# A change to a kernel

A Trainium2 kernel in Tile. Each change is traced through the code before it is run; then its result is given, and at the end why.

## The inputs

From the reference program:

~~~python
D_MODEL = 1024
BATCH = 1
SEQ = 256
DEPTH = 2
N_MIXERS = 2
N_A = (DEPTH + 1) // 2
N_B = DEPTH // 2
SSM_EXPAND = 2
D_INNER = SSM_EXPAND * D_MODEL
SSM_HEAD_DIM = 64
SSM_HEADS = D_INNER // SSM_HEAD_DIM
SSM_GROUPS = 8
SSM_HPG = SSM_HEADS // SSM_GROUPS
SSM_STATE = 128
CONV_K = 4
CONV_DIM = D_INNER + 2 * SSM_GROUPS * SSM_STATE
SSM_IN_DIM = D_INNER + CONV_DIM + SSM_HEADS
NORM_GROUP = D_INNER // SSM_GROUPS
CHUNK = 128
DT_MIN = 0.001
DT_MAX = 0.1
MLA_HEADS = 16
Q_LORA = 384
KV_LORA = 256
QK_NOPE = 64
QK_ROPE = 32
V_DIM = 64
QK_DIM = QK_NOPE + QK_ROPE
MLA_IN_DIM = Q_LORA + KV_LORA + QK_ROPE
ROPE_THETA = 10000.0
Q_BLOCK = 128
D_FF = 2816
EPS = 1e-6
DEPTH_2 = 1
CHUNK_2 = 64
MLSTM_HEADS = 4
MLSTM_HD = D_MODEL // MLSTM_HEADS
MLSTM_W = MLSTM_HEADS * MLSTM_HD
DIFF_HEADS = 8
DIFF_HD = D_MODEL // (2 * DIFF_HEADS)
DIFF_W = DIFF_HEADS * 2 * DIFF_HD
RET_HEADS = 4
RET_HD = D_MODEL // RET_HEADS
RET_W = RET_HEADS * RET_HD
N_IN = sum(IN_SIZES)
def setup_inputs(seed=0):
    out = dict(first_inputs(seed))
    for name, value in second_inputs(seed + 1).items():
        if name != "x":
            out[name + "_2"] = value
    return out
def setup_inputs(seed=0):
    import zlib
    import numpy as np
    out = dict(_drawn_inputs(seed))
    spreads = {}
    factors = {'mla_q_a_norm': 6.337,
     'mla_q_norm': 6.525,
     'mla_k_norm': 6.452,
     'diff_lambda_2': 5.429,
     'diff_subln_2': 2.903}
    for name, (base, spread) in spreads.items():
        noise = np.random.default_rng([zlib.crc32(name.encode()), seed]).standard_normal(out[name].shape)
        drawn = base * np.exp(spread * noise) if base else spread * noise
        out[name] = __import__('jax').numpy.asarray(drawn.astype(out[name].dtype))
    for name, factor in factors.items():
        out[name] = (out[name] * factor).astype(out[name].dtype)
    return out
~~~

## The kernel

This version passes the check below. Parts that the changes do not touch are left out, as marked.

~~~python
import math
from contextlib import ExitStack
import numpy as np
import concourse.bacc as _bacc
import concourse.bass as bass
import concourse.tile as tile
from concourse import mybir
from concourse.bass_utils import run_bass_kernel_spmd as _run
F32 = mybir.dt.float32
F32R = mybir.dt.float32r
I32 = mybir.dt.int32
AF = mybir.ActivationFunctionType
ALU = mybir.AluOpType
AX = mybir.AxisListType
P = 128
S = 256
NT = S // P
D = 1024
DFF = 2816
EPS = 1e-6
BIG = 1e30
SLOT = 1032
_INS = [
# ... lines 24 to 30 left out
_WEIGHTS = [
# ... lines 32 to 36 left out
    def __init__(self, total):
        self.buf = np.empty(total, np.float32)
        self.off = 0
    def add(self, a):
        kt, n = a.shape[0] // P, a.shape[1]
        o, sz = self.off, a.size
        self.buf[o:o + sz].reshape(P, kt, n)[...] = a.reshape(kt, P, n).transpose(1, 0, 2)
        self.off += sz
        return o
class Columns:
    def __init__(self, rows):
        self.rows, self.parts, self.n, self.at = rows, [], 0, {}
    def add(self, name, a):
        a = np.asarray(a, np.float32).reshape(self.rows, -1)
        self.parts.append(a)
        self.at[name] = (self.n, a.shape[1])
        self.n += a.shape[1]
    def array(self):
        return np.ascontiguousarray(np.concatenate(self.parts, axis=1))
def pcol(v):
    v = np.asarray(v)
    k = v.shape[-1] // P
    return np.moveaxis(v.reshape(v.shape[:-1] + (k, P)), -1, 0)
# ... lines 60 to 103 left out
class Kernel:
    def __init__(self, ctx, tc, I, A, W, cols):
        self.tc, self.nc, self.I, self.A, self.W = tc, tc.nc, I, A, W
        self.c, self.r, self.g, self.b = cols
        self.n = 0
        pool = lambda name, bufs=1, **kw: ctx.enter_context(tc.tile_pool(name=name, bufs=bufs, **kw))
# ... lines 110 to 120 left out
    def nm(self, s):
        self.n += 1
        return f"{s}{self.n}"
    def slot(self, dt=F32, tag="s"):
        return self.st.tile([P, SLOT], dt, tag=tag, name=self.nm("slot"))
    def work(self, shape=(P, 512), tag="w", dt=F32, bufs=None):
        kw = {"bufs": bufs or {"w": 8, "h": 6}[tag]}
        return self.wk.tile(list(shape), dt, tag=tag, name=self.nm(tag), **kw)
    def small(self, n, tag=None, bufs=4):
        return self.sm.tile([P, n], F32, tag=tag or f"sm{n}", name=self.nm("sm"), bufs=bufs)
    def pacc(self):
        return self.acc.tile([P, 512], F32, tag="acc", name=self.nm("acc"))
    def paux(self):
        return self.aux.tile([P, 512], F32, tag="aux", name=self.nm("aux"))
    def col(self, name):
        o, n = self.c.at[name]
        return self.ct[:, o:o + n]
    def row(self, name):
        o, n = self.r.at[name]
        return self.rt[:, o:o + n]
    def unit(self, a, pool=False):
# ... lines 142 to 145 left out
        raw = self.raw.tile([P, 2048], F32, tag="raw", name=self.nm("raw"))
        h = self.wh.tile([P, 2048], F32R, tag="wh", name=self.nm("wh"))
        l = self.wl.tile([P, 2048], F32R, tag="wl", name=self.nm("wl"))
# ... lines 149 to 158 left out
    def mm3(self, out, lhs, rhs, start, stop):
        (lh, ll), (rh, rl) = lhs, rhs
        mm = self.nc.tensor.matmul
        mm(out, lhsT=lh, rhs=rh, start=start, stop=False)
        mm(out, lhsT=lh, rhs=rl, start=False, stop=False)
        mm(out, lhsT=ll, rhs=rh, start=False, stop=stop)
    def mm(self, out, lhsT, rhs, start=True, stop=True):
        self.nc.tensor.matmul(out, lhsT=lhsT, rhs=rhs, start=start, stop=stop)
    def tr(self, out, in_):
        k = in_.shape[0]
        self.nc.tensor.transpose(out=out, in_=in_, identity=self.col("ident")[:k, :k])
    def split(self, h, l, src, scale=None):
        nc = self.nc
        if scale is None:
            nc.scalar.activation(out=h, in_=src, func=AF.Copy)
            nc.vector.tensor_tensor(out=l, in0=src, in1=h.bitcast(F32), op=ALU.subtract)
        else:
            nc.scalar.activation(out=h, in_=src, func=AF.Copy, scale=scale)
            nc.vector.scalar_tensor_tensor(out=l, in0=src, scalar=scale, in1=h.bitcast(F32),
                                           op0=ALU.mult, op1=ALU.subtract)
    def tokens(self, accs, aT, units, n, last=1):
        K = sum(kt for kt, _ in units)
# ... lines 181 to 191 left out
    def kunits(self, a, kmax=4, pool=False):
        K = a.shape[0] // P
        return [(min(kmax, K - k), (lambda k=k: self.unit(a[k * P:min(K, k + kmax) * P], pool)))
                for k in range(0, K, kmax)]
    def features(self, ps, xT, a):
        U = self.unit(a)
        nf = a.shape[1] // P
        for f in range(nf):
            for k in range(8):
                w = (U[0][:, k, f * P:(f + 1) * P], U[1][:, k, f * P:(f + 1) * P])
                self.mm3(ps[:, f * S:(f + 1) * S], w, xT(k, None), k == 0, k == 7)
# ... lines 203 to 217 left out
    def norm(self, x, gain, by_token=False):
        nc = self.nc
        ss = self.small(4, "ss")
        H = [self.xt.tile([P, 4, S], F32R, tag="xh", name=self.nm("xh")) for _ in range(2)]
        L = [self.xt.tile([P, 4, S], F32R, tag="xl", name=self.nm("xl")) for _ in range(2)]
# ... lines 223 to 240 left out
        def xT(k, t):
            sl = slice(0, S) if t is None else slice(t * P, (t + 1) * P)
            return H[k // 4][:, k % 4, sl], L[k // 4][:, k % 4, sl]
        return xT, [r[:, t:t + 1] for t in range(NT)]
    def rows_of(self, r):
        nc = self.nc
        ps = self.paux()
        for t in range(NT):
            dg = self.work((P, S), "h")[:, :P]
            nc.vector.tensor_scalar(out=dg, in0=self.col("ident"), scalar1=r[t], scalar2=None, op0=ALU.mult)
            self.mm(ps[:, t * P:(t + 1) * P], self.ones, dg)
        rb = self.xt.tile([P, S], F32, tag="rb", bufs=1, name=self.nm("rb"))
        nc.vector.tensor_copy(out=rb, in_=ps[:, :S])
        return rb
    def scale_rows(self, out, ps, rb, nf):
        self.nc.vector.tensor_tensor(out=out.rearrange("p (f n) -> p f n", f=nf),
                                     in0=ps.rearrange("p (f n) -> p f n", f=nf),
                                     in1=rb.unsqueeze(1).to_broadcast([P, nf, S]), op=ALU.mult)
# ... lines 259 to 274 left out
    def setup(self, w0):
        nc, A = self.nc, self.A
        self.x = [self.xp.tile([P, D], F32, name=f"x{t}") for t in range(NT)]
        self.ct = self.const.tile([P, self.c.n], F32, name="ct")
        self.rt = self.const.tile([P, self.r.n], F32, name="rt")
# ... lines 280 to 282 left out
        for hf in range(2):
            for t in range(NT):
                sl = slice(hf * 512, (hf + 1) * 512)
                nc.sync.dma_start(out=self.x[t][:, sl], in_=A["x"][t * P:(t + 1) * P, sl])
            first.append(self.unit(w0[hf * S:(hf + 1) * S, :]))
        self.mhalf = self.const.tile([P, 64], F32, name="mhalf")
        nc.vector.memset(self.mhalf, -0.5)
        self.ones = self.const.tile([P, P], F32, name="ones")
        nc.vector.memset(self.ones, 1.0)
        self.trg = self.const.tile([P, P], F32R, name="trg")
        return [(2, lambda u=u: u) for u in first]
    def more_constants(self):
        nc, A = self.nc, self.A
        n0 = self.c.at["tri_le"][0]
        nc.sync.dma_start(out=self.ct[:, n0:], in_=A["cols"][:, n0:])
        nc.sync.dma_start(out=self.rt, in_=A["rows"].to_broadcast([P, self.r.n]))
        self.posi = self.const.tile([P, NT], I32, name="posi")
        nc.sync.dma_start(out=self.posi, in_=A["pos"].rearrange("o (t p) -> p (o t)", p=P))
# ... lines 301 to 332 left out
        def aT(k, t):
            hv, lv = gT[k // 4]
            return hv[:, k % 4, t * P:(t + 1) * P], lv[:, k % 4, t * P:(t + 1) * P]
        self.out_proj(aT, wd, post)
    def out_proj(self, aT, w, post):
        for hf in range(2):
            ps = [self.pacc() for _ in range(NT)]
            self.tokens(ps, aT, self.kunits(w[:, hf * 512:(hf + 1) * 512]), 512, last=1 + hf)
            post(hf, ps)
    def add_scaled(self, s):
        def post(hf, ps):
            for t in range(NT):
                xs = self.x[t][:, hf * 512:(hf + 1) * 512]
                self.nc.vector.scalar_tensor_tensor(out=xs, in0=ps[t], scalar=s, in1=xs, op0=ALU.mult, op1=ALU.add)
        return post
    def mamba(self, gain, w_in, w_out, post):
# ... lines 349 to 351 left out
        def gate(g):
            pz = [self.pacc() for _ in range(NT)]
            self.tokens(pz, xT, self.kunits(w_in[:, g * S:g * S + 512]), 512)
            o = self.slot()[:, :2 * 512].rearrange("p (t n) -> p t n", t=2)
            for t in range(NT):
                nc.scalar.activation(out=o[:, t, :], in_=pz[t], func=AF.Silu, scale=r[t])
            return o
        sz = gate(0)
        ps = self.pacc()
# ... lines 361 to 363 left out
        ps = self.paux()
        for t in range(NT):
            self.tr(ps[:, t * 32:(t + 1) * 32], dtf[:, t * P:(t + 1) * P])
        keep = lambda n, nm: self.st.tile([P, n], F32, tag=nm, bufs=1, name=nm)
        dt, da = keep(64, "dt"), keep(64, "da")
        two = lambda a: a.rearrange("p (c h) -> p c h", c=2)
# ... lines 370 to 376 left out
        ps = self.paux()
# ... lines 378 to 385 left out
        def decay(g):
            dc = self.slot()
            for c in range(2):
                R = self.slot(F32R)[:, :1024]
# ... lines 390 to 431 left out
        for _ in prev:
            pass
        def aT(k, t):
            q = oT[k // 8]
            i, kk = (k % 8) // 4, k % 4
            sl = slice(kk * S + t * P, kk * S + (t + 1) * P)
            return q[i][:, sl], q[2 + i][:, sl]
        self.out_proj(aT, w_out, post)
    def conv(self, out, u, w, f, b=None):
        V = self.nc.vector
        wc = lambda j: self.col(w)[:, 4 * f + j:4 * f + j + 1]
        if b is None:
            V.tensor_scalar(out=out, in0=u, scalar1=wc(3), scalar2=None, op0=ALU.mult)
        else:
            self.nc.scalar.activation(out=out, in_=u, func=AF.Identity, scale=wc(3), bias=self.col(b)[:, f:f + 1])
        for j in (1, 2, 3):
            V.scalar_tensor_tensor(out=out[:, j:], in0=u[:, :S - j], scalar=wc(3 - j), in1=out[:, j:],
                                   op0=ALU.mult, op1=ALU.add)
    def ssd(self, g, xbc, decay, dt, ex, sz, oT):
        nc, V = self.nc, self.nc.vector
        B, C = xbc[:, 0:S], xbc[:, S:2 * S]
        X = [xbc[:, 2 * S:3 * S], xbc[:, 3 * S:4 * S]]
# ... lines 454 to 457 left out
        ps = self.paux()
        for c in range(2):
            sl = slice(c * P, (c + 1) * P)
            self.mm(ps[:, sl], B[:, sl], C[:, sl])
        self.tr(ps[:, S:S + P], B[:, :P])
# ... lines 463 to 486 left out
        py = self.paux()
        for c in range(2):
            for h in range(4):
                sl = slice(c * S + h * 64, c * S + (h + 1) * 64)
                self.mm(py[:, sl], decay[:, c * 512 + h * P:c * 512 + (h + 1) * P], xdt[:, sl])
        st = self.work((P, S), "h")
# ... lines 493 to 509 left out
        for c in range(2):
            sl = slice(c * S, (c + 1) * S)
            V.tensor_scalar(out=xd[:, sl], in0=xd[:, sl], scalar1=rr[:, c:c + 1], scalar2=None, op0=ALU.mult)
        pt = self.paux()
# ... lines 514 to 517 left out
        for f in range(2):
            k = (2 * g + f) % 8
            sl = slice((k % 4) * S, (k % 4 + 1) * S)
            self.split(oT[k // 4][:, sl], oT[2 + k // 4][:, sl], pt[:, f * S:(f + 1) * S],
                       scale=self.col("ssm_norm")[:, 2 * g + f:2 * g + f + 1])
    def rope_tables(self):
# ... lines 524 to 526 left out
        c = lambda nm: self.const.tile([P, n], F32, name=nm)
# ... lines 528 to 560 left out
    def rotate(self, out, x, g, heads):
        V = self.nc.vector
        tb = [a.unsqueeze(2).to_broadcast([P, NT, heads, 16]) for a in self.rope[g]]
        x1, x2 = x[:, :, :, :16], x[:, :, :, 16:]
        w = self.work((P, S), "h")[:, :NT * heads * 16].rearrange("p (t h f) -> p t h f", t=NT, h=heads)
        V.tensor_tensor(out=out[:, :, :, :16], in0=x1, in1=tb[0], op=ALU.mult)
        V.tensor_tensor(out=w, in0=x2, in1=tb[1], op=ALU.mult)
        V.tensor_tensor(out=out[:, :, :, :16], in0=out[:, :, :, :16], in1=w, op=ALU.subtract)
        w = self.work((P, S), "h")[:, :NT * heads * 16].rearrange("p (t h f) -> p t h f", t=NT, h=heads)
        V.tensor_tensor(out=out[:, :, :, 16:], in0=x2, in1=tb[2], op=ALU.mult)
        V.tensor_tensor(out=w, in0=x1, in1=tb[3], op=ALU.mult)
        V.tensor_tensor(out=out[:, :, :, 16:], in0=out[:, :, :, 16:], in1=w, op=ALU.add)
# ... lines 573 to 580 left out
        hv, lv = (a[:, :nk * S].rearrange("p (k n) -> p k n", k=nk) for a in (h, l))
        ss = self.small(2)
        for t in range(NT):
            junk = self.work(tag="w")
            nc.scalar.activation(out=junk[:, :n], in_=src[t], func=AF.Square, accum_out=ss[:, t:t + 1])
            ps = self.paux()
            for i in range(nk):
                self.tr(ps[:, i * P:(i + 1) * P], src[t][:, i * P:(i + 1) * P])
            tmp = self.work(tag="w")[:, :n].rearrange("p (k n) -> p k n", k=nk)
            nc.vector.tensor_tensor(out=tmp, in0=ps[:, :n].rearrange("p (k n) -> p k n", k=nk),
                                    in1=gain.unsqueeze(2).to_broadcast([P, nk, P]), op=ALU.mult)
            self.split(hv[:, :, t * P:(t + 1) * P], lv[:, :, t * P:(t + 1) * P], tmp)
        rr = self.small(2)
        self.rsq(rr, ss, n, ss)
        def aT(k, t):
            return hv[:, k, t * P:(t + 1) * P], lv[:, k, t * P:(t + 1) * P]
        return aT, [rr[:, t:t + 1] for t in range(NT)]
    def heads_T(self, src, gain):
        o = self.slot()
        for hp in range(2):
            ps = self.paux()
            for i in range(2):
                for t in range(NT):
                    self.tr(ps[:96, i * S + t * P:i * S + (t + 1) * P], src[:, t, 2 * hp + i, :])
            self.nc.scalar.activation(out=o[:96, hp * 512:(hp + 1) * 512], in_=ps[:96, :], func=AF.Copy,
                                      scale=self.col(gain)[:96, :])
        return o[:96, :1024].rearrange("p (h n) -> p h n", h=4)
    def mla(self, gain, w_in, w_q, w_kv, w_out, post):
        nc, V = self.nc, self.nc.vector
        xT, r = self.norm(self.x, gain)
        cq = {}
        for i, c0, n in ((1, 384, 288), (0, 0, 384)):
            ps = [self.pacc() for _ in range(NT)]
            self.tokens(ps, xT, self.kunits(w_in[:, c0:c0 + n]), n)
            o = [self.work(tag="w")[:, :n] for _ in range(NT)]
            for t in range(NT):
                nc.scalar.activation(out=o[t], in_=ps[t][:, :n], func=AF.Copy, scale=r[t])
            cq[i] = o
            if i == 1:
                kvT_in, rkv = self.lora([a[:, :256] for a in cq[1]], 256, self.col("kva"))
        qT_in, rq = self.lora(cq[0], 384, self.col("qa"))
        wkv = w_kv.reshape(256, 16, 128)
        wk, wv = wkv[:, :, :64].reshape(256, 1024), wkv[:, :, 64:].reshape(256, 1024)
        vt = [self.slot() for _ in range(NT)]
        oT = [self.slot(F32R) for _ in range(4)]
        kr = self.st.tile([P, NT, 1, 32], F32, tag="kr", bufs=1, name="kr")
        qs, ks, ka, q, k, pr = {}, {}, {}, {}, {}, {}
        def rope_k():
            ss = self.small(2)
            for t in range(NT):
                junk = self.work(tag="w")
                nc.scalar.activation(out=junk[:, :32], in_=cq[1][t][:, 256:], func=AF.Square, accum_out=ss[:, t:t + 1])
            rk = self.small(2)
            self.rsq(rk, ss, 32, ss)
            kn = self.work((P, S), "h")[:, :64].rearrange("p (t h f) -> p t h f", t=NT, h=1)
            for t in range(NT):
                V.tensor_scalar(out=kn[:, t, 0, :], in0=cq[1][t][:, 256:], scalar1=rk[:, t:t + 1], scalar2=None,
                                op0=ALU.mult)
            self.rotate(kr, kn, "kr", 1)
        def Av(i):
            ps = [self.pacc() for _ in range(NT)]
            self.tokens(ps, kvT_in, self.kunits(wv[:, i * 512:i * 512 + 512]), 512)
            for t in range(NT):
                nc.scalar.activation(out=vt[t][:, i * 512:i * 512 + 512], in_=ps[t], func=AF.Copy, scale=rkv[t])
        def Ak(i):
            ps = [self.pacc() for _ in range(NT)]
            self.tokens(ps, kvT_in, self.kunits(wk[:, i * 512:i * 512 + 512]), 512)
            o, sq = self.slot()[:, :1024], self.slot()[:, :1024]
            self.evac_sq(ps, o, sq, rkv, 512)
            m, rs = self.small(16), self.small(16)
            V.tensor_reduce(out=m, in_=sq.rearrange("p (g n) -> p g n", n=64), axis=AX.X, op=ALU.add)
            self.rsq(rs, m, 64, m)
            ks[i] = o, rs
        def Bk(i):
            o, rs = ks.pop(i)
            for hh in range(2):
                a = self.slot()[:, :768].rearrange("p (t h d) -> p t h d", t=NT, h=4)
                k4 = o.rearrange("p (t h d) -> p t h d", t=NT, h=8)[:, :, hh * 4:hh * 4 + 4, :]
                rb = rs.rearrange("p (t h) -> p t h", t=NT)[:, :, hh * 4:hh * 4 + 4].unsqueeze(3)
                V.tensor_tensor(out=a[:, :, :, :64], in0=k4, in1=rb.to_broadcast([P, NT, 4, 64]), op=ALU.mult)
                nc.gpsimd.tensor_copy(out=a[:, :, :, 64:], in_=kr.to_broadcast([P, NT, 4, 32]))
                ka[2 * i + hh] = a
        def Ck(hb):
            k[hb] = self.heads_T(ka.pop(hb), "kn")
        def Aq(hb):
            ps = [self.pacc() for _ in range(NT)]
            self.tokens(ps, qT_in, self.kunits(w_q[:, hb * 384:(hb + 1) * 384]), 384)
            o, sq = self.slot()[:, :768], self.slot()[:, :768]
            self.evac_sq(ps, o, sq, rq, 384)
            s3, m, rs = self.small(24), self.small(16), self.small(16)
            V.tensor_reduce(out=s3, in_=sq.rearrange("p (g n) -> p g n", n=32), axis=AX.X, op=ALU.add)
            s3v = s3.rearrange("p (g i) -> p g i", i=3)
            V.tensor_tensor(out=m[:, :8], in0=s3v[:, :, 0], in1=s3v[:, :, 1], op=ALU.add)
            V.tensor_scalar(out=m[:, :8], in0=m[:, :8], scalar1=0.5, scalar2=None, op0=ALU.mult)
            V.tensor_copy(out=m[:, 8:], in_=s3v[:, :, 2])
            self.rsq(rs, m, 32, m)
            qs[hb] = o, rs
        def Bq(hb):
            o, rs = qs[hb]
            q4 = o.rearrange("p (t h d) -> p t h d", t=NT, h=4)
            b = lambda a, n: a.rearrange("p (t h) -> p t h", t=NT).unsqueeze(3).to_broadcast([P, NT, 4, n])
            V.tensor_tensor(out=q4[:, :, :, :64], in0=q4[:, :, :, :64], in1=b(rs[:, :8], 64), op=ALU.mult)
            qr = self.work((P, S), "h").rearrange("p (t h d) -> p t h d", t=NT, h=4)
            V.tensor_tensor(out=qr, in0=q4[:, :, :, 64:], in1=b(rs[:, 8:], 32), op=ALU.mult)
            self.rotate(q4[:, :, :, 64:], qr, "qr", 4)
            qs[hb] = q4
        def Cq(hb):
            q[hb] = self.heads_T(qs.pop(hb), "qn")
        def S1(hb):
            pr[hb] = self.mla_scores(q.pop(hb), k.pop(hb))
        def S2(hb):
            pr[hb] = self.mla_probs(*pr[hb])
        def S3(hb):
            self.mla_pv(hb, pr.pop(hb), vt, oT)
        Ak(0), Av(0), rope_k(), Aq(0), Bk(0), Aq(1), Bq(0), Ck(0), Ak(1), Cq(0), Bq(1), Av(1), Ck(1), S1(0), Cq(1)
        Aq(2), Bk(1), S2(0), S1(1), Aq(3), Bq(2), S3(0), S2(1), Ck(2), Cq(2), Bq(3), S3(1), S1(2), Ck(3), Cq(3)
        aT = self.slots_T(oT)
        acc = [[self.pacc() for _ in range(NT)] for _ in range(2)]
        def out(k0):
            for hf in range(2):
                U = self.unit(w_out[k0 * P:(k0 + 4) * P, hf * 512:(hf + 1) * 512], pool=True)
                for t in range(NT):
                    for i in range(4):
                        self.mm3(acc[hf][t], aT(k0 + i, t), (U[0][:, i, :], U[1][:, i, :]), k0 + i == 0, k0 + i == 7)
        out(0), S2(2), S1(3), S3(2), S2(3), S3(3), out(4)
        for hf in range(2):
            post(hf, acc[hf])
    def evac_sq(self, ps, out, sq, rr, n):
        for t in range(NT):
            sl = slice(t * n, (t + 1) * n)
            self.nc.scalar.activation(out=sq[:, sl], in_=ps[t][:, :n], func=AF.Square, scale=rr[t])
            self.nc.vector.tensor_scalar(out=out[:, sl], in0=ps[t][:, :n], scalar1=rr[t], scalar2=None, op0=ALU.mult)
    def mla_scores(self, q, k):
        nc, V = self.nc, self.nc.vector
        scale = 96 ** -0.5
        mask = self.col("mla_mask")
        mn, sm = self.small(8, "mn"), self.small(8, "sum")
        p = [self.work(tag="w"), self.slot()]
        pv = [p[0].rearrange("p (h n) -> p h n", h=4), p[1][:, :1024].rearrange("p (h n) -> p h n", h=4)]
        for t in range(NT):
            ke = (t + 1) * P
            per = 512 // ke
            for h in range(4):
                if h % per == 0:
                    ps = self.paux()
                sc = ps[:, (h % per) * ke:(h % per + 1) * ke]
                self.mm(sc, q[:, h, t * P:(t + 1) * P], k[:, h, :ke])
                i = t * 4 + h
                V.tensor_tensor_reduce(out=pv[t][:, h, :], in0=sc, in1=mask[:, S - ke:], scale=-scale, scalar=3e38,
                                       op0=ALU.add, op1=ALU.min, accum_out=mn[:, i:i + 1])
                nc.scalar.activation(out=pv[t][:, h, :], in_=pv[t][:, h, :], func=AF.Exp, scale=-1.0,
                                     bias=mn[:, i:i + 1], accum_out=sm[:, i:i + 1])
        return pv, sm
    def mla_probs(self, pv, sm):
        nc, V = self.nc, self.nc.vector
        rs = self.small(8)
        V.reciprocal(out=rs, in_=sm)
        pT = {}
        for t in range(NT):
            for h in range(4):
                V.tensor_scalar(out=pv[t][:, h, :], in0=pv[t][:, h, :], scalar1=rs[:, t * 4 + h:t * 4 + h + 1],
                                scalar2=None, op0=ALU.mult)
            for kb in range(t + 1):
                ps = self.paux()
                for h in range(4):
                    self.tr(ps[:, h * P:(h + 1) * P], pv[t][:, h, kb * P:(kb + 1) * P])
                o = self.work(tag="w")
                nc.scalar.activation(out=o, in_=ps, func=AF.Copy)
                pT[t, kb] = o
        return pT
    def mla_pv(self, hb, pT, vt, oT):
        po = self.paux()
        for i in range(2):
            for t in range(NT):
                for kb in range(t + 1):
                    for hh in range(2):
                        h = 2 * i + hh
                        c = (4 * hb + h) * 64
                        self.mm(po[hh * 64:(hh + 1) * 64, i * S + t * P:i * S + (t + 1) * P], vt[kb][:, c:c + 64],
                                pT[t, kb][:, h * P:(h + 1) * P], kb == 0, kb == t)
        kk = 2 * hb
        sl = slice((kk % 4) * S, (kk % 4) * S + 512)
        self.split(oT[kk // 4][:, sl], oT[2 + kk // 4][:, sl], po)
    def gates(self, g8, hst):
        nc, V = self.nc, self.nc.vector
        lf, c = self.small(8, "lf"), self.small(8, "cc")
        t4 = lambda a: a.rearrange("p (t h) -> p t h", t=NT)
        for t in range(NT):
            V.tensor_scalar(out=lf[:, 4 * t:4 * t + 4], in0=g8[t][:, 4:], scalar1=-1.0, scalar2=None, op0=ALU.mult)
        self.softplus(lf, lf)
        V.tensor_scalar(out=lf, in0=lf, scalar1=-1.0, scalar2=None, op0=ALU.mult)
        ps = self.paux()
        self.mm(ps[:, 0:4], self.col("tri_le"), lf[:, 0:4])
        self.mm(ps[:, 4:8], self.ones, lf[:, 0:4], True, False)
        self.mm(ps[:, 4:8], self.col("tri_le"), lf[:, 4:8], False, True)
        b = self.small(8, "bb")
        V.tensor_copy(out=b, in_=ps[:, :8])
        for t in range(NT):
            V.tensor_tensor(out=c[:, 4 * t:4 * t + 4], in0=g8[t][:, :4], in1=b[:, 4 * t:4 * t + 4], op=ALU.subtract)
        ps = self.paux()
        for t in range(NT):
            self.tr(ps[:4, t * P:(t + 1) * P], c[:, 4 * t:4 * t + 4])
        cT = self.work((P, S), "h")
        V.tensor_copy(out=cT[:4, :], in_=ps[:4, :S])
        cm = self.work((P, S), "h")
        V.tensor_tensor_scan(out=cm[:4, :], data0=cT[:4, :], data1=cT[:4, :], initial=0.0, op0=ALU.max, op1=ALU.max)
        ps = self.paux()
        for t in range(NT):
            self.tr(ps[:, 4 * t:4 * t + 4], cm[:4, t * P:(t + 1) * P])
        guard = self.st.tile([P, 8], F32, tag="guard", bufs=1, name="guard")
        V.tensor_tensor(out=guard, in0=ps[:, :8], in1=b, op=ALU.add)
        nc.scalar.activation(out=guard, in_=guard, func=AF.Exp, scale=-1.0)
        Wt = []
        for hp in range(2):
            w = self.slot()[:, :768]
            ps = self.paux()
            for i in range(2):
                h = 2 * hp + i
                self.mm(ps[:, i * S:(i + 1) * S], self.col("ident")[:4, h:h + 1].to_broadcast([4, P]), cm[:4, :])
            for i in range(2):
                h = 2 * hp + i
                V.scalar_tensor_tensor(out=w[:, i * 384:i * 384 + S], in0=ps[:, i * S:(i + 1) * S],
                                       scalar=c[:, h:h + 1], in1=self.col("big_gt"), op0=ALU.subtract, op1=ALU.max)
                V.scalar_tensor_tensor(out=w[:, i * 384 + S:(i + 1) * 384], in0=ps[:, i * S + P:(i + 1) * S],
                                       scalar=c[:, 4 + h:5 + h], in1=self.col("big_gt")[:, :P],
                                       op0=ALU.subtract, op1=ALU.max)
            nc.scalar.activation(out=w, in_=w, func=AF.Exp, scale=-1.0)
            Wt += [w[:, :384], w[:, 384:]]
        return Wt, guard
    def qk_scores(self, b):
        q, k = [b[:, :S], b[:, S:2 * S]], [b[:, 2 * S:3 * S], b[:, 3 * S:4 * S]]
        ps = self.paux()
        for d in range(2):
            self.mm(ps[:, :S], k[d][:, :P], q[d], d == 0, d == 1)
        for d in range(2):
            self.mm(ps[:, S:S + P], k[d][:, P:], q[d][:, P:], d == 0, d == 1)
        return ps[:, :384]
    def head_out(self, o, h, oT):
        ps = self.paux()
        for f in range(2):
            for t in range(NT):
                self.tr(ps[:, f * S + t * P:f * S + (t + 1) * P], o[:, t * S + f * P:t * S + (f + 1) * P])
        kk = 2 * h
        sl = slice((kk % 4) * S, (kk % 4) * S + 512)
        self.split(oT[kk // 4][:, sl], oT[2 + kk // 4][:, sl], ps)
    def slots_T(self, oT):
        def aT(k, t):
            sl = slice((k % 4) * S + t * P, (k % 4) * S + (t + 1) * P)
            return oT[k // 4][:, sl], oT[2 + k // 4][:, sl]
        return aT
    def tok_block(self, xT, w):
        ps = [self.pacc() for _ in range(NT)]
        self.tokens(ps, xT, self.kunits(w), w.shape[1])
        return ps
    def qk_pair(self, xT, rb, w, out, conv=None):
        ps = self.pacc()
        self.features(ps, xT, w)
        if conv is None:
            self.scale_rows(out, ps, rb, 2)
            return
        u, v = self.work(tag="w"), self.work(tag="w")
        self.scale_rows(u, ps, rb, 2)
        for i in range(2):
            self.conv(v[:, i * S:(i + 1) * S], u[:, i * S:(i + 1) * S], "mconv", conv + i)
        self.nc.scalar.activation(out=out, in_=v, func=AF.Silu)
    def block2(self, gain, w, w_m, w_d, w_r, w_out, post):
        nc, V = self.nc, self.nc.vector
        off, o = {}, 0
        for nme, sz in zip(("mq", "mk", "mv", "mo", "mi", "mf", "dq", "dk", "dv", "rq", "rk", "rv", "rg", "gates"),
                           (D, D, D, D, 4, 4, D, D, D, D, D, D, D, 3 * D)):
            off[nme], o = o, o + sz
        cols = lambda nme, a, n: w[:, off[nme] + a:off[nme] + a + n]
        xT, r = self.norm(self.x, gain)
        rb = self.rows_of(r)
        r2 = self.small(2, "r2")
        rh = []
        for t in range(NT):
            V.tensor_scalar(out=r2[:, t:t + 1], in0=r[t], scalar1=0.5, scalar2=None, op0=ALU.mult)
            rh.append(r2[:, t:t + 1])
        va = [self.slot().rearrange("p (h n) -> p h n", h=4) for _ in range(NT)]
        for t in range(NT):
            V.memset(va[t][:, :, 256:257], 1.0)
        wmv = np.concatenate([cols("mi", 0, 8), cols("mv", 0, D)], 1)
        g8 = []
        for i in range(3):
            ps = self.tok_block(xT, wmv[:, 344 * i:344 * i + 344])
            for t in range(NT):
                if i == 0:
                    g = self.small(8, "g8")
                    V.scalar_tensor_tensor(out=g, in0=ps[t][:, :8], scalar=r[t], in1=self.row("gate_bias"),
                                           op0=ALU.mult, op1=ALU.add)
                    g8.append(g)
# ... lines 873 to 884 left out
        def pairs(n, q, k, conv=False):
            def f0():
                qk[n] = self.slot()
                self.qk_pair(xT, rb, q, qk[n][:, :512], 2 * n[1] if conv else None)
            def f1():
                self.qk_pair(xT, rb, k, qk[n][:, 512:1024], 8 + 2 * n[1] if conv else None)
            return [f0, f1]
        def tok(n, w, func, scale, then=None):
            def f():
                ps = self.tok_block(xT, w)
                tk[n] = self.slot()
                for t in range(NT):
                    nc.scalar.activation(out=tk[n][:, t * 512:(t + 1) * 512], in_=ps[t], func=func, scale=scale[t])
                if then is not None:
                    then(tk[n])
            return f
        def sig(a):
            V.tensor_scalar(out=a[:, :1024], in0=a[:, :1024], scalar1=0.5, scalar2=0.5, op0=ALU.mult, op1=ALU.add)
        def mlstm(h, oT):
            sc = self.qk_scores(qk.pop(("m", h)))
            pm = self.work(tag="w")
            V.scalar_tensor_tensor(out=pm[:, :384], in0=sc, scalar=1.0 / 16, in1=Wt[h], op0=ALU.mult, op1=ALU.mult)
            yield
            num = [self.paux() for _ in range(NT)]
# ... lines 909 to 930 left out
            yield
            self.head_out(hm, h, oT)
        def ret(h, oT):
            sc = self.qk_scores(qk.pop(("r", h)))
            pm = self.work(tag="w")
            V.tensor_tensor(out=pm[:, :384], in0=sc, in1=mk[h // 2][:, (h % 2) * 384:(h % 2 + 1) * 384], op=ALU.mult)
            yield
            ps = self.paux()
            vr = tk["rv", h // 2]
            vh = [vr[:, t * 512 + (h % 2) * S:t * 512 + (h % 2 + 1) * S] for t in range(NT)]
            self.mm(ps[:, :S], pm[:, :P], vh[0])
            self.mm(ps[:, S:], pm[:, P:S], vh[0], True, False)
            self.mm(ps[:, S:], pm[:, S:S + P], vh[1], False, True)
            ss, rr = self.small(2), self.small(2)
            for t in range(NT):
                junk = self.work((P, S), "h")
                nc.scalar.activation(out=junk, in_=ps[:, t * S:(t + 1) * S], func=AF.Square, accum_out=ss[:, t:t + 1])
            self.rsq(rr, ss, S, ss)
            hr = self.work(tag="w")
            sg = tk["rg", h // 2]
            for t in range(NT):
                V.scalar_tensor_tensor(out=hr[:, t * S:(t + 1) * S], in0=ps[:, t * S:(t + 1) * S], scalar=rr[:, t:t + 1],
                                       in1=sg[:, t * 512 + (h % 2) * S:t * 512 + (h % 2 + 1) * S],
                                       op0=ALU.mult, op1=ALU.mult)
            yield
            self.head_out(hr, h, oT)
        def diff(hp, oT):
            b = qk.pop(("d", hp))
            vd, bias = tk["dv", hp // 2], db[hp // 2]
            st = []
            for i in range(2):
                h = 2 * hp + i
                st.append(self.diff_scores(b[:, i * S:(i + 1) * S], b[:, 512 + i * S:512 + (i + 1) * S],
                                           bias[:, (h % 4) * S:(h % 4 + 1) * S]))
                if i == 0:
                    yield
            st[0] = self.diff_probs(*st[0], lamt)
            yield
            st[1] = self.diff_probs(*st[1], lamt)
            vh = lambda i: [vd[:, t * 512 + ((2 * hp + i) % 4) * P:t * 512 + ((2 * hp + i) % 4 + 1) * P] for t in range(NT)]
            st[0] = self.diff_pv(st[0], vh(0))
            yield
            st[1] = self.diff_pv(st[1], vh(1))
            yield
            pd = self.paux()
            for i in range(2):
                for t in range(NT):
                    self.tr(pd[:, i * S + t * P:i * S + (t + 1) * P], st[i][:, t * P:(t + 1) * P])
            kk = 2 * hp
            sl = slice((kk % 4) * S, (kk % 4) * S + 512)
            self.split(oT[kk // 4][:, sl], oT[2 + kk // 4][:, sl], pd, scale=self.subln)
        mk = [self.slot() for _ in range(2)]
        o0 = self.b.at["ret"][0]
        for i in range(2):
            nc.gpsimd.dma_start(out=mk[i][:, :768], in_=self.A["cols2"][:, o0 + 768 * i:o0 + 768 * i + 768])
        db = {}
        o1 = self.b.at["diff"][0]
        def bias(i):
            def f():
                db[i] = self.slot()
                nc.gpsimd.dma_start(out=db[i][:, :1024], in_=self.A["cols2"][:, o1 + 1024 * i:o1 + 1024 * i + 1024])
            return f
        new = lambda: [self.slot(F32R) for _ in range(4)]
        oM = new()
        oR, oD = [], []
        lamt = self.lam()
        items = []
        for h in range(4):
            f = pairs(("m", h), cols("mq", 256 * h, 256), cols("mk", 256 * h, 256), True)
            if h % 2 == 0:
                f.append(tok(("mo", h // 2), cols("mo", 256 * h, 512), AF.Tanh, rh, sig))
            items.append((f, lambda h=h: mlstm(h, oM)))
        for h in range(4):
            f = pairs(("r", h), cols("rq", 256 * h, 256), cols("rk", 256 * h, 256))
            if h % 2 == 0:
                f.append(tok(("rv", h // 2), cols("rv", 256 * h, 512), AF.Copy, r))
                f.append(tok(("rg", h // 2), cols("rg", 256 * h, 512), AF.Silu, r))
            if h == 0:
                f.append(lambda: oR.extend(new()))
            items.append((f, lambda h=h: ret(h, oR)))
        mrg = lambda wg, a, ww, first: [(lambda hf=hf: self.merge(xT, rh, cols("gates", wg, D), self.slots_T(a), ww, y,
                                                                  first, hf)) for hf in range(2)]
        for hp in range(4):
            f = pairs(("d", hp), cols("dq", 256 * hp, 256), cols("dk", 256 * hp, 256))
            if hp % 2 == 0:
                f.append(tok(("dv", hp // 2), cols("dv", 256 * hp, 512), AF.Copy, r))
                f.append(bias(hp // 2))
            if hp == 0:
                f = mrg(0, oM, w_m, True) + f
                f.append(lambda: oD.extend(new()))
            items.append((f, lambda hp=hp: diff(hp, oD)))
        last = mrg(2 * D, oR, w_r, False)
        for f in items[0][0]:
            f()
        prev = iter(())
        for i, (_, mkgen) in enumerate(items):
            fills = items[i + 1][0] if i + 1 < len(items) else last
            cur = mkgen()
            fi = iter(fills)
            n = 0
            while True:
                live = [next(prev, 0), next(cur, 0)] if n else [next(cur, 0)]
                n += 1
                f = next(fi, None)
                if f is not None:
                    f()
                if f is None or n >= 3:
                    break
            for f in fi:
                next(cur, 0), f()
            for _ in prev:
                pass
            prev = cur
        for _ in prev:
            pass
        for f in mrg(D, oD, w_d, False):
            f()
        H = [self.xt.tile([P, 4, S], F32R, tag="xh", name=self.nm("xh")) for _ in range(2)]
        L = [self.xt.tile([P, 4, S], F32R, tag="xl", name=self.nm("xl")) for _ in range(2)]
        for hf in range(2):
            for t in range(NT):
                ps = self.paux()
                for i in range(4):
                    self.tr(ps[:, i * P:(i + 1) * P], y[t][:, hf * 512 + i * P:hf * 512 + (i + 1) * P])
                self.split(H[hf][:, :, t * P:(t + 1) * P], L[hf][:, :, t * P:(t + 1) * P],
                           ps.rearrange("p (k n) -> p k n", k=4), scale=0.5)
        yT = lambda k, t: (H[k // 4][:, k % 4, t * P:(t + 1) * P], L[k // 4][:, k % 4, t * P:(t + 1) * P])
        self.out_proj(yT, w_out, post)
    def lam(self):
        nc, V = self.nc, self.nc.vector
        lm, l2 = self.row("lam"), self.small(4, "lam")
        for i in range(2):
            j = self.work((P, S), "h")
            V.tensor_tensor_reduce(out=j[:, :64], in0=lm[:, 128 * i:128 * i + 64], in1=lm[:, 128 * i + 64:128 * i + 128],
                                   scale=1.0, scalar=0.0, op0=ALU.mult, op1=ALU.add, accum_out=l2[:, i:i + 1])
        nc.scalar.activation(out=l2[:, :2], in_=l2[:, :2], func=AF.Exp)
        V.tensor_tensor(out=l2[:, 2:3], in0=l2[:, 0:1], in1=l2[:, 1:2], op=ALU.subtract)
        V.tensor_scalar(out=l2[:, 2:3], in0=l2[:, 2:3], scalar1=0.8 - 0.6, scalar2=None, op0=ALU.add)
        V.tensor_scalar(out=l2[:, 3:4], in0=self.col("subln"), scalar1=1.0 - (0.8 - 0.6), scalar2=None, op0=ALU.mult)
        self.subln = l2[:, 3:4]
        return l2[:, 2:3]
    def diff_scores(self, q, k, bias):
        nc, V = self.nc, self.nc.vector
        mn, sm = self.small(4, "dmn"), self.small(4, "dsm")
        p = [self.work((P, S), "h"), self.work(tag="w")]
        for t in range(NT):
            ke = (t + 1) * P
            ps = self.paux()
            for c in range(2):
                sl = slice(c * 64, (c + 1) * 64)
                sc, pc, i = ps[:, c * ke:(c + 1) * ke], p[t][:, c * ke:(c + 1) * ke], 2 * t + c
                self.mm(sc, q[sl, t * P:(t + 1) * P], k[sl, :ke])
                V.tensor_tensor_reduce(out=pc, in0=sc, in1=bias[:, S - ke:], scale=-0.125, scalar=3e38,
                                       op0=ALU.add, op1=ALU.min, accum_out=mn[:, i:i + 1])
                nc.scalar.activation(out=pc, in_=pc, func=AF.Exp, scale=-1.0, bias=mn[:, i:i + 1],
                                     accum_out=sm[:, i:i + 1])
        return p, sm
    def diff_probs(self, p, sm, lam):
        nc, V = self.nc, self.nc.vector
        rs = self.small(4, "drs")
        V.reciprocal(out=rs, in_=sm)
        ps = self.paux()
        for t in range(NT):
            ke = (t + 1) * P
            p1, p2 = p[t][:, :ke], p[t][:, ke:2 * ke]
            V.tensor_scalar(out=p2, in0=p2, scalar1=rs[:, 2 * t + 1:2 * t + 2], scalar2=lam, op0=ALU.mult, op1=ALU.mult)
            V.scalar_tensor_tensor(out=p1, in0=p1, scalar=rs[:, 2 * t:2 * t + 1], in1=p2, op0=ALU.mult, op1=ALU.subtract)
            for kb in range(t + 1):
                self.tr(ps[:, (t + kb) * P:(t + kb + 1) * P], p1[:, kb * P:(kb + 1) * P])
        aT = self.work(tag="w")
        nc.scalar.activation(out=aT[:, :384], in_=ps[:, :384], func=AF.Copy)
        return aT
    def diff_pv(self, aT, v):
        nc, V = self.nc, self.nc.vector
        po = self.paux()
        self.mm(po[:, :P], aT[:, :P], v[0])
        self.mm(po[:, P:S], aT[:, P:S], v[0], True, False)
        self.mm(po[:, P:S], aT[:, S:S + P], v[1], False, True)
        ss, rr = self.small(2), self.small(2)
        for t in range(NT):
            junk = self.work((P, S), "h")
            nc.scalar.activation(out=junk[:, :P], in_=po[:, t * P:(t + 1) * P], func=AF.Square, accum_out=ss[:, t:t + 1])
        self.rsq(rr, ss, P, ss)
        od = self.work((P, S), "h")
        for t in range(NT):
            V.tensor_scalar(out=od[:, t * P:(t + 1) * P], in0=po[:, t * P:(t + 1) * P], scalar1=rr[:, t:t + 1],
                            scalar2=None, op0=ALU.mult)
        return od
    def merge(self, xT, rh, wg, aT, w, y, first, hf):
        nc, V = self.nc, self.nc.vector
        sl = slice(hf * 512, (hf + 1) * 512)
        pg = self.tok_block(xT, wg[:, sl])
        th = [self.work(tag="w") for _ in range(NT)]
        for t in range(NT):
            nc.scalar.activation(out=th[t], in_=pg[t], func=AF.Tanh, scale=rh[t])
        po = self.tok_block(aT, w[:, sl])
        for t in range(NT):
            out = y[t][:, sl] if first else th[t]
            V.scalar_tensor_tensor(out=out, in0=th[t], scalar=1.0, in1=po[t], op0=ALU.add, op1=ALU.mult)
            if not first:
                nc.gpsimd.tensor_tensor(out=y[t][:, sl], in0=y[t][:, sl], in1=th[t], op=ALU.add)
    def add_normed(self, gname, out=False):
        nc, V = self.nc, self.nc.vector
        keep = {}
        def post(hf, ps):
            if hf == 0:
                o0 = self.g.at[gname][0]
                keep["g"] = self.slot()[:, :D]
                nc.gpsimd.dma_start(out=keep["g"], in_=self.A["rows2"][:, o0:o0 + D].to_broadcast([P, D]))
                keep["ss"] = self.small(4, "ss")
                keep["pg"] = [self.slot()[:, :D] for _ in range(NT)]
            g, ss, pg = keep["g"], keep["ss"], keep["pg"]
            sl = slice(hf * 512, (hf + 1) * 512)
            for t in range(NT):
                junk = self.work(tag="w")
                nc.scalar.activation(out=junk, in_=ps[t], func=AF.Square, accum_out=ss[:, 2 * t + hf:2 * t + hf + 1])
                V.scalar_tensor_tensor(out=pg[t][:, sl], in0=ps[t], scalar=32.0, in1=g[:, sl], op0=ALU.mult, op1=ALU.mult)
                if hf == 0:
                    continue
                s1, rr = self.small(1, "s1"), self.small(1, "s1")
                V.tensor_scalar(out=s1, in0=ss[:, 2 * t:2 * t + 1], scalar1=ss[:, 2 * t + 1:2 * t + 2], scalar2=D * EPS,
                                op0=ALU.add, op1=ALU.add)
                nc.gpsimd.tensor_tensor(out=rr, in0=s1, in1=self.mhalf[:, :1], op=ALU.pow)
                for h in range(2):
                    s2 = slice(h * 512, (h + 1) * 512)
                    xs = self.x[t][:, s2]
                    V.scalar_tensor_tensor(out=xs, in0=pg[t][:, s2], scalar=rr, in1=xs, op0=ALU.mult, op1=ALU.add)
                    if out:
                        nc.sync.dma_start(out=self.A["out"][t * P:(t + 1) * P, s2], in_=xs)
        return post
    def run(self, upto):
        I = self.I
        first = self.setup(I["ffn_w_gate"][0, 0, :512, :512])
        o, n = self.c.at["gains"]
        G = lambda i: self.ct[:, o + 8 * i:o + 8 * i + 8]
        o2 = self.c.at["gains2"][0]
        G2 = lambda i: self.ct[:, o2 + 8 * i:o2 + 8 * i + 8]
        half = self.add_scaled(0.5)
        F = lambda i, j: (I["ffn_w_gate"][i, j], I["ffn_w_up"][i, j], I["ffn_w_down"][i, j], half)
        stages = [
            lambda: (self.ffn(G(0), *F(0, 0), first=first), self.rope_tables()),
            lambda: self.mamba(G(1), I["ssm_w_in"][0], I["ssm_w_out"][0], self.add_scaled(1.0)),
            lambda: self.ffn(G(2), *F(0, 1)),
            lambda: self.ffn(G(3), *F(1, 0)),
            lambda: self.mla(G(4), I["mla_w_in"][0], I["mla_w_q_b"][0], I["mla_w_kv_b"][0], I["mla_w_out"][0],
                             self.add_scaled(1.0)),
            lambda: self.ffn(G(5), *F(1, 1)),
            lambda: self.block2(G2(0), I["w_in_2"][0], I["w_mlstm_out_2"][0], I["w_diff_out_2"][0],
                                I["w_ret_out_2"][0], I["w_out_2"][0], self.add_normed("g1")),
            lambda: self.ffn(G2(2), I["w_ffn_in_2"][0][:, :DFF], I["w_ffn_in_2"][0][:, DFF:], I["w_ffn_out_2"][0],
                             self.add_normed("g3", True), by_token=True),
        ]
        for s in stages[:upto]:
            s()
        if upto < len(stages):
            for t in range(NT):
                self.nc.sync.dma_start(out=self.A["out"][t * P:(t + 1) * P, :], in_=self.x[t])
def build(inputs, upto=99):
    I = {k: np.asarray(inputs[k]) for k in _INS}
    cols = constants(I)
    total = sum(I[k].size for k in _WEIGHTS) + 96 * D
    W = Weights(total)
    arrays = {"cols": cols[0].array(), "rows": cols[1].array(), "rows2": cols[2].array(),
              "cols2": cols[3].array(), "x": np.ascontiguousarray(I["x"].reshape(S, D)),
              "pos": np.ascontiguousarray(I["positions"]).astype(np.int32, copy=False)}
    nc = _bacc.Bacc("TRN2", target_bir_lowering=False, num_devices=1)
    A = {k: nc.dram_tensor(k, a.shape, mybir.dt.from_np(a.dtype), kind="ExternalInput").ap()
         for k, a in arrays.items()}
    A["w"] = nc.dram_tensor("w", (total,), F32, kind="ExternalInput").ap()
    A["out"] = nc.dram_tensor("out", (S, D), F32, kind="ExternalOutput").ap()
    with tile.TileContext(nc) as tc, ExitStack() as ctx:
        k = Kernel(ctx, tc, I, A, W, cols)
        k.run(upto)
    arrays["w"] = W.buf
    return nc, arrays, W.off == total
def kernel(**inputs):
    nc, arrays, full = build(inputs)
    assert full
    r = _run(nc, [arrays], core_ids=[0])
    return r.results[0]["out"].reshape(1, S, D)
~~~

## The check

Each version is built for the chip and then run in the instruction-level simulator with its race detector on. The run must end, and the outputs must be finite and agree with the reference within bounds. A version can fail by a data race, a semaphore race, a deadlock, NaN or inf, wrong values, a read of memory that it has not written, or a refusal by the build. The simulator fills memory that was never written with NaN and refuses most reads of bytes that still belong to an earlier tile. Tile gives a tile its slot at its first write; tiles of one tag take their slots in the order in which the code first writes them, while other ready work may be reordered; a deadlock over slots is found when the kernel is built.

## Change 1, to the kernel above

~~~diff
--- before.py
+++ after.py
@@ -723,8 +723,9 @@
             for h in range(4):
                 if h % per == 0:
                     ps = self.paux()
+                    for i in range(per):
+                        self.mm(ps[:, i * ke:(i + 1) * ke], q[:, h + i, t * P:(t + 1) * P], k[:, h + i, :ke])
                 sc = ps[:, (h % per) * ke:(h % per + 1) * ke]
-                self.mm(sc, q[:, h, t * P:(t + 1) * P], k[:, h, :ke])
                 i = t * 4 + h
                 V.tensor_tensor_reduce(out=pv[t][:, h, :], in0=sc, in1=mask[:, S - ke:], scale=-scale, scalar=3e38,
                                        op0=ALU.add, op1=ALU.min, accum_out=mn[:, i:i + 1])
@@ -1073,13 +1074,15 @@
         nc, V = self.nc, self.nc.vector
         mn, sm = self.small(4, "dmn"), self.small(4, "dsm")
         p = [self.work((P, S), "h"), self.work(tag="w")]
-        for t in range(NT):
-            ke = (t + 1) * P
-            ps = self.paux()
+        ps = [self.paux() for _ in range(2)]
+        for t in range(NT):
             for c in range(2):
                 sl = slice(c * 64, (c + 1) * 64)
-                sc, pc, i = ps[:, c * ke:(c + 1) * ke], p[t][:, c * ke:(c + 1) * ke], 2 * t + c
-                self.mm(sc, q[sl, t * P:(t + 1) * P], k[sl, :ke])
+                self.mm(ps[c][:, t * P:(2 * t + 1) * P], q[sl, t * P:(t + 1) * P], k[sl, :(t + 1) * P])
+        for t in range(NT):
+            ke = (t + 1) * P
+            for c in range(2):
+                sc, pc, i = ps[c][:, t * P:t * P + ke], p[t][:, c * ke:(c + 1) * ke], 2 * t + c
                 V.tensor_tensor_reduce(out=pc, in0=sc, in1=bias[:, S - ke:], scale=-0.125, scalar=3e38,
                                        op0=ALU.add, op1=ALU.min, accum_out=mn[:, i:i + 1])
                 nc.scalar.activation(out=pc, in_=pc, func=AF.Exp, scale=-1.0, bias=mn[:, i:i + 1],
~~~

### Trace

1. The diff.
- Hunk 1, `mla_scores`: when `h % per == 0`, all `per` score matmuls are issued into the new `aux` tile `ps` before any reduce; the per-head `self.mm(sc, ...)` is removed. It touches tag `aux`, `q`, `k`, and the name `i`.
- Hunk 2, `diff_scores`: one `aux` tile per `t` becomes one per `c`; all four matmuls come first, into `ps[c][:, t*P:(2*t+1)*P]`; the reduces read `ps[c][:, t*P:t*P+ke]`. It touches tag `aux`, `q[sl]`, `k[sl]`. No semaphore is written by hand in either hunk.

2. Hunk 1, indices. t=0: ke=128, per=4. At h=0, i=0..3 writes columns 0:128, 128:256, 256:384, 384:512 from heads 0..3. Head h reads `sc = ps[:, (h % per) * ke:...]`, so h=3 reads 384:512, written by i=3 with head 3. t=1: ke=256, per=2. At h=0, heads 0 and 1 go to 0:256 and 256:512; at h=2 a fresh tile takes heads 2 and 3. The largest head index is 2+1=3, inside `h=4` of `heads_T`. Each tile holds 512 fp32, 2048 bytes, one bank. Every read has its writer with the right head.

3. Does the inner `for i` corrupt the column of `mn` and `sm`? `i = t * 4 + h` follows it and precedes both uses, so the indices stay 0..7.

4. Hunk 1, written-bits. `self.mm` defaults to `start=True, stop=True`. The Trainium skill's "PSUM — Partial Sum Buffer" states that such a matmul clears the bits of the bank, not the data, and that unwritten bytes stay readable. The four outputs are disjoint and nothing accumulates, so columns 0:128 survive the next three matmuls. All four operands start at partition 0 with K=96, one row position. The first `tensor_tensor_reduce` reads a bank that TensorE writes; Tile orders same-bank accesses of two engines within a tile, so it follows the writes.

5. Hunk 2, shapes. t=0: output 0:128, lhsT `q[sl, 0:128]` is 64×128, rhs `k[sl, :128]` is 64×128. t=1: output 128:384, width 256, lhsT `q[sl, 128:256]`, rhs `k[sl, :256]`. The reads are 0:128 for t=0 and 128:128+256=384 for t=1, the same ranges in the same tile `ps[c]`. `pc` keeps widths 128 and 256, as does `bias[:, S - ke:]`; `i = 2 * t + c` runs 0..3. Columns 384:512 are neither written nor read.

6. Hunk 2, bank collision between TensorE writes? c=0 takes partitions 0:64 and c=1 partitions 64:128, two row tiles. The PSUM page warns that different row tiles writing one bank at once raise a collision. The issue order is now (t0,c0)→ps[0], (t0,c1)→ps[1], (t1,c0)→ps[0], (t1,c1)→ps[1]. `ps[0]` receives only rows 0:64 and `ps[1]` only rows 64:128, and two live tiles sit in different banks. The two writes into one bank share a row tile, and the same page states that matmuls start and complete in program order. The line `ps = [self.paux() for _ in range(2)]`, indexed by `c`, closes it.

7. Waits that go away. Before, the c=1 matmul wrote the bank the c=0 reduce was reading and was held behind that reduce. That wait vanishes, and step 6 shows the separate tiles make it needless. A following writer of the same bank, such as the next call's matmul or the `tr` in `diff_probs`, uses a new tile and gets the slot only after the release, which depends on the last reduce.

8. Slots of `aux`. Both tiles are now live together: the reduce (t0,c0) follows the fourth-issued group in `ps[0]`, and the (t0,c1) write between needs the second slot. The pool's `bufs` is set in `__init__`, which is left out. The printed `num = [self.paux() for _ in range(NT)]` in `mlstm` takes two at once, though its uses are left out. Are other `aux` tiles open across a `diff_scores` call? In `ret`, `sc` is consumed before the first `yield` and `ps` before the second; `head_out` closes its tile in `split`. `diff_probs` closes its tile with the Copy to `aT`, `diff_pv` with the writes of `od`, and `pd` with `split`. `merge`, `tok` and `qk_pair` use `pacc`. So the peak is two, and every earlier tile's release depends only on earlier code. The reduces write `p[0]` (tag `h`) then `p[1]` (tag `w`) in the old order, with no new SBUF tile. Hunk 1 keeps three tiles, each consumed before the next is needed. No cycle appears.

9. Weighing. Values are unchanged: same operands, same reduce order, every read range written. The riskiest new accesses are the back-to-back matmuls from rows 0:64 and 64:128, closed by the per-`c` tiles `ps[c]`. The remaining doubt is the unprinted slot count of `aux`, needing two. The version is expected to pass.

Verdict before the run: it passes the check (chance of passing: 92 in 100).

### Result

The version passed the check.

## Why change 1 passed

A near version failed with a data race:

~~~text
PsumBankConflict: PSUM bank conflict (core 0): PE WRITE(aux1799_11649) and the earlier PE WRITE(aux1799_11649) both use PSUM bank 7, partitions 0-31, and nothing orders them: the earlier instruction is PE instruction #7182 and engine PE is only synchronized with PE instructions through #7133. PSUM collision: two Tensor Engine matmuls from different row tiles (stationary operands at SBUF partitions 0 and 64, tiling mode 64x128) write the same PSUM bank quadrant (partitions 0-127 and 0-127) without ordering. The PE array runs different row tiles of one tiling mode concurrently; on trn2 this is NRT error 1004 (PSUM_COLLISION) at 4 or more fp32 columns per matmul and silently wrong sums at 1-2 c [cut]
~~~

From that version to this one:

~~~diff
--- before.py
+++ after.py
@@ -1075,12 +1075,13 @@
         mn, sm = self.small(4, "dmn"), self.small(4, "dsm")
         p = [self.work((P, S), "h"), self.work(tag="w")]
-        for t in range(NT):
-            ke = (t + 1) * P
-            ps = self.paux()
+        ps = [self.paux() for _ in range(2)]
+        for t in range(NT):
             for c in range(2):
                 sl = slice(c * 64, (c + 1) * 64)
-                self.mm(ps[:, c * ke:(c + 1) * ke], q[sl, t * P:(t + 1) * P], k[sl, :ke])
+                self.mm(ps[c][:, t * P:(2 * t + 1) * P], q[sl, t * P:(t + 1) * P], k[sl, :(t + 1) * P])
+        for t in range(NT):
+            ke = (t + 1) * P
             for c in range(2):
-                sc, pc, i = ps[:, c * ke:(c + 1) * ke], p[t][:, c * ke:(c + 1) * ke], 2 * t + c
+                sc, pc, i = ps[c][:, t * P:t * P + ke], p[t][:, c * ke:(c + 1) * ke], 2 * t + c
                 V.tensor_tensor_reduce(out=pc, in0=sc, in1=bias[:, S - ke:], scale=-0.125, scalar=3e38,
                                        op0=ALU.add, op1=ALU.min, accum_out=mn[:, i:i + 1])
~~~

The exposed place is `diff_scores`. With `sl = slice(c * 64, (c + 1) * 64)`, c=0 takes its stationary operand from partition 0 and c=1 from partition 64: two row tiles. The rule stands in the Trainium skill's "PSUM — Partial Sum Buffer": different row tiles must not write one bank at the same time. The message states the same.

The near version issued both matmuls back to back into one tile, `self.mm(ps[:, c * ke:(c + 1) * ke], q[sl, t * P:(t + 1) * P], k[sl, :ke])`, and moved the reduces behind them. Its message names one `aux` tile for both writes, stationary operands at partitions 0 and 64 and tiling mode 64x128, which fits this pair.

The original kernel also wrote both row tiles into one tile. There the c=0 `tensor_tensor_reduce` stood between them, so the c=1 matmul waited for a read that had waited for the c=0 matmul.

Here `ps = [self.paux() for _ in range(2)]` with output `ps[c][:, t * P:(2 * t + 1) * P]` gives each row tile its own live tile and bank. Columns 0:128 and 128:384 are written and read alike. In `mla_scores` the grouped matmuls all start at partition 0 with K=96. On the chip: not run.

The trace in hindsight. Step 6 decided it: `ps[0]` takes only rows 0:64 and `ps[1]` only rows 64:128, which keeps apart the two writes that the near version's message names. Step 7 named the wait that protected the original. One clause of step 8 is false: "the reduce (t0,c0) follows the fourth-issued group in `ps[0]`". The last write into `ps[0]` is (t1,c0), the third matmul issued; the fourth goes to `ps[1]`. In code order both tiles are still live together, since (t0,c1) is issued between the two writes of `ps[0]`. Step 8 rested on the left-out `bufs` of `aux` and the left-out uses of `num`. The result settles that doubt: the build found no deadlock over slots.

To carry over. When matmuls are pulled ahead of their PSUM readers, check the start partition of each stationary operand that writes one PSUM tile: if they differ, as 0 and 64 do, in one tiling mode and one bank quadrant, the reader between them may have been the only ordering, and each row tile needs its own tile and bank, or a wait or an explicit drain between the matmuls.
